# A change to a kernel

A Trainium2 kernel in raw Bass. Each change is traced through the code before it is run; then its result is given, and at the end why.

## The inputs

From the reference program:

~~~python
D_MODEL = 1024
BATCH = 1
SEQ = 512
DEPTH = 2
N_MIXERS = 2
N_REC_LAYERS = (DEPTH + 1) // 2
N_ATT_LAYERS = DEPTH // 2
EPS = 1e-6
D_RNN = D_MODEL
RG_BLOCKS = 4
RG_BW = D_RNN // RG_BLOCKS
CONV_W = 4
RG_C = 8.0
H_ATT = 16
D_QK = 64
D_V = 64
D_LAT = 128
H_IDX = 8
D_IDX = 64
TOPK_MAX = 256
Q_BLOCK = 128
ATT_SCALE = D_QK ** -0.5
IDX_W_SCALE = (H_IDX ** -0.5) * (D_IDX ** -0.5)
ATT_IN_SPLITS = [H_ATT * D_QK,
                 H_ATT * D_QK + D_LAT,
                 H_ATT * D_QK + D_LAT + H_IDX * D_IDX,
                 H_ATT * D_QK + D_LAT + H_IDX * D_IDX + D_IDX]
ATT_IN_DIM = ATT_IN_SPLITS[-1] + H_IDX
NUM_BUCKETS = 32
MAX_DISTANCE = 128
MAX_EXACT = NUM_BUCKETS // 2
D_FF = 4 * D_MODEL
DEPTH_2 = 1
GLA_HEADS = 4
GLA_KEY_DIM = D_MODEL // 2
GLA_VALUE_DIM = D_MODEL
GLA_HEAD_K = GLA_KEY_DIM // GLA_HEADS
GLA_HEAD_V = GLA_VALUE_DIM // GLA_HEADS
GATE_RANK = 16
GATE_NORMALIZER = 16.0
CHUNK = 64
POOL_GROUPS = 4
POOL_WIDTH = D_MODEL // 2
def setup_inputs(seed=0):
    out = dict(first_inputs(seed))
    for name, value in second_inputs(seed + 1).items():
        if name != "x":
            out[name + "_2"] = value
    return out
def setup_inputs(seed=0):
    import zlib
    import numpy as np
    out = dict(_drawn_inputs(seed))
    spreads = {}
    factors = {'rec_b_a': 8.0,
     'rec_b_x': 8.0,
     'att_kv_norm_g': 8.0,
     'rel_bias': 2.812,
     'b_decay_fwd_2': 4.916,
     'b_decay_bwd_2': 4.915,
     'gla_norm_2': 3.555,
     'pool_scale_2': 2.723,
     'norm_ffn_2': 2.672}
    for name, (base, spread) in spreads.items():
        noise = np.random.default_rng([zlib.crc32(name.encode()), seed]).standard_normal(out[name].shape)
        drawn = base * np.exp(spread * noise) if base else spread * noise
        out[name] = __import__('jax').numpy.asarray(drawn.astype(out[name].dtype))
    for name, factor in factors.items():
        out[name] = (out[name] * factor).astype(out[name].dtype)
    return out
~~~

## The kernel

This version passes the check below. Parts that the changes do not touch are left out, as marked.

~~~python
import concourse.bass as bass
from concourse import mybir
from contextlib import ExitStack
import numpy as np
F = mybir.dt.float32
R = mybir.dt.float32r
BF = mybir.dt.bfloat16
U32 = mybir.dt.uint32
ALU = mybir.AluOpType
ACT = mybir.ActivationFunctionType
KB = 1024
S = 512
FG = [(0, 8), (8, 8), (16, 6)]
class Ring:
    def __init__(self, banks, filled, emptied):
        self.banks, self.filled, self.emptied, self.slot = banks, filled, emptied, {}
    def add(self, *labels):
        for label in labels:
            assert label not in self.slot, label
            self.slot[label] = len(self.slot)
# ... lines 21 to 23 left out
    def bank(self, label):
        return self.banks[self.place(label)[0]]
# ... lines 26 to 28 left out
    def full(self, label):
        b, k = self.place(label)
        return self.filled[b], k + 1
    def free(self, label):
        b, k = self.place(label)
        return self.emptied[b], k + 1
    def put(self, label):
        return self.filled[self.place(label)[0]], 1
    def take(self, label):
        return self.emptied[self.place(label)[0]], 1
class Steps:
    def __init__(self, sem):
        self.sem, self.n = sem, 0
    def inc(self):
        self.n += 1
        return self.sem, 1
# ... lines 45 to 57 left out
def program(nc, I, out, scratch):
    ctx = ExitStack()
    def sem(name):
        return ctx.enter_context(nc.semaphore(name))
# ... lines 62 to 73 left out
    X = at("X", o_x, [128, 8, S])
    Ahi = at("Ahi", o_ahi, [128, 8, S], R)
    Alo = at("Alo", o_alo, [128, 8, S], R)
    stage = [at("stage", o_stage + i * 8 * KB, [128, 8, 256]) for i in range(2)]
    whi = [at("whi", o_whi + i * 8 * KB, [128, 8, 256], R) for i in range(2)]
    wlo = [at("wlo", o_wlo + i * 8 * KB, [128, 8, 256], R) for i in range(2)]
# ... lines 80 to 92 left out
    def f32(ap):
        return ap.bitcast(F)
    ident = const("ident", [128, 128])
    identb = const("identb", [128, 128], BF)
    ones = const("ones", [128, 128])
    onesc = const("onesc", [128, 1])
    epsc = const("epsc", [128, 1])
    cols0 = const("cols0", [128, 16])
    cols1 = const("cols1", [128, 128])
    cols2 = const("cols2", [128, 64])
    maskf = const("maskf", [128, 128])
    maskb = const("maskb", [128, 128])
    half = const("half", [128, 16])
    spl = const("spl", [128, 24])
    gnh = const("gnh", [128, 8])
    rtok = const("rtok", [128, 4])
    negb = const("negb", [128, 8])
    gfm = const("gfm", [128, 8])
    oss = const("oss", [128, 8])
    dec = at("dec", o_const + 4 * KB + 512, [128, 2, 8])
    banks = [ctx.enter_context(nc.psum_tensor(f"bank{i}", [128, 512], F)) for i in range(8)]
    ring = Ring(banks[:6], [sem(f"s_full{i}") for i in range(6)], [sem(f"s_free{i}") for i in range(6)])
# ... lines 115 to 128 left out
    r1, r2, nr1, nr2 = {}, {}, 0, 0
# ... lines 130 to 136 left out
    def c0(l, c):
        return cols0[:, 8 * l + c:8 * l + c + 1]
    def c1(name, i=0, n=1):
        return cols1[:, r1[name] + i:r1[name] + i + n]
    def c2(name, i=0, n=1):
        return cols2[:, r2[name] + i:r2[name] + i + n]
    units, u_of, u_end, on_pool = [], {}, {}, set()
    def wpiece(ap, k0, nk, n0, n, dst=0):
        return (slice(0, nk), slice(dst, dst + n), ap[k0 * 128:(k0 + nk) * 128, n0:n0 + n].rearrange("(k p) n -> p k n", p=128))
    def unit(label, *pieces):
        u_of[label] = len(units)
# ... lines 148 to 182 left out
    for label, n0 in ((("Q", 0), Q0), (("K", 0), K0), (("V", 0), V0), (("V", 1), V0 + 256), (("Q", 1), Q0 + 256), (("R", 0), R0),
                      (("K", 1), K0 + 256), (("R", 1), R0 + 256), (("GA", 0), GA0), (("V", 2), V0 + 512), (("R", 2), R0 + 512),
                      (("GA", 1), GA0 + 256), (("V", 3), V0 + 768), (("R", 3), R0 + 768), (("GA", 2), GA0 + 512), (("GA", 3), GA0 + 768)):
# ... lines 186 to 188 left out
    panels(("ya",), I["w_branch_gla_2"][0, :, :], 0, 1024)
    panels(("wo2",), I["w_out_2"][0, :, :], 0, 1024)
    plan_ffn(0)
    for g in range(3):
        if g < 2:
            plan_ffn(g + 1)
# ... lines 195 to 200 stand in the diff
        loaded[u % 2] += 16 * len(pieces)
        t_load.append(loaded[u % 2])
    def blocks(name, n, hook=()):
        for m in range(n):
            ring.add((*name, m))
            if m % 2 == 1 or m == n - 1:
                u_end[(*name, m // 2)] = (*name, m)
            if m == 1:
                ring.add(*hook)
    def pair(unit_label, *labels):
        ring.add(*labels)
        u_end[unit_label] = labels[-1]
    dot_groups = [[("dot", j, h) for h in range(i, i + 4)] for j in (1, 2, 3, 0) for i in (0, 4)]
    def ring_mlp(l):
        blocks(("up", l, 0), 8, [("root", l)])
        for g in range(4):
# ... lines 217 to 224 stand in the diff
    blocks(("gate",), 8)
    blocks(("ro",), 8)
    ring_mlp(0)
    pair("ckw", "c", "kw")
    ring.add("root_a")
    ring.add(("qi", 0), ("qi", 1), "wit", "cn", *dot_groups[0])
    u_end["qi", 0] = ("qi", 1)
    pair(("qi", 1), ("qi", 2), ("qi", 3))
    ring.add(*dot_groups[1], ("gv", 0), ("gv", 1))
    for m in range(8):
# ... lines 235 to 237 left out
        u_end["q", m // 2] = ("q", m)
# ... lines 239 to 257 left out
    for h in range(4):
# ... lines 259 to 268 left out
        u_end[between] = ("r", 1) if h == 0 else ("gz", 2 * (h - 1) + 1)
# ... lines 270 to 273 left out
        elif h < 3:
# ... lines 275 to 277 left out
    blocks(("gb",), 8)
    blocks(("u",), 4)
    for m in range(4):
        ring.add(("ya", m))
        u_end["ya", m // 2] = ("ya", m)
    ring.add(*[("pb", c) for c in range(8)])
    for m in range(4, 8):
        ring.add(("ya", m))
        u_end["ya", m // 2] = ("ya", m)
    blocks(("wo2",), 8)
    def ring_ffn(g):
        for j in range(0, FG[g][1], 2):
            pair(("fg", g, j), ("fg", g, j), ("fg", g, j + 1))
            if g == 0 and j == 0:
                ring.add("root_f")
            pair(("fu", g, j), ("fu", g, j), ("fu", g, j + 1))
    ring_ffn(0)
# ... lines 295 to 302 stand in the diff
    CONST = {name: i + 1 for i, name in enumerate(["ident0", "identb0", "ones", "onesc", "eps", "ident", "identb",
                                                   "maskf0", "maskb0", "maskf1", "masks", "maskb1", "maskb2"])}
    s_ahi, s_alo = sem("s_ahi"), sem("s_alo")
    FILL = {"rec": 0, "mlp0": 8, "att": 16, "mlp1": 24, "gla": 32, "ffn": 40}
    s_sq = sem("s_sq")
    SQ = {"mlp0": 0, "att": 8, "mlp1": 16, "ffn": 24, "out": 32}
    s_rstd = sem("s_rstd")
    RSTD = {"mlp0": 1, "att": 2, "mlp1": 3, "gla": 4, "ffn": 5}
    s_dve, s_act = sem("s_dve_steps"), sem("s_act_steps")
    s_ssq, s_diag, s_vec = sem("s_ssq"), sem("s_diag"), sem("s_vec")
    s_xc, s_xch, s_xcl, s_spl, s_spl2 = sem("s_xc"), sem("s_xch"), sem("s_xcl"), sem("s_spl"), sem("s_spl2")
    s_v, s_dec, s_a2, s_w1, s_r, s_ux, s_scan = (sem(n) for n in ("s_v", "s_dec", "s_a2", "s_w1", "s_r", "s_ux", "s_scan"))
    s_gelu, s_tap = sem("s_gelu"), sem("s_tap")
    s_mix, s_yh, s_yl = sem("s_mix"), sem("s_yh"), sem("s_yl")
    s_q, s_hhi, s_hlo = sem("s_q"), sem("s_hhi"), sem("s_hlo")
    s_uk, s_uv, s_sc, s_oh, s_kk = (sem(n) for n in ("s_uk", "s_uv", "s_sc", "s_oh", "s_kk"))
    s_g = [sem(f"s_g{i}") for i in range(2)]
    s_kkd, s_csq, s_c = (sem(n) for n in ("s_kkd", "s_csq", "s_c"))
    s_pen, s_found = [sem(f"s_pen{j}") for j in range(4)], sem("s_found")
    s_sco = [sem(f"s_sco{j}") for j in range(4)]
    s_rel, s_relp, s_relw = sem("s_rel"), sem("s_relp"), sem("s_relw")
    s_exp, s_rec, s_p, s_pv = (sem(n) for n in ("s_exp", "s_rec", "s_p", "s_pv"))
    s_osh, s_osl = sem("s_osh"), sem("s_osl")
    s_tsa, s_tsp = sem("s_tsa"), sem("s_tsp")
    s_wd, s_wp, s_ic, s_cm = sem("s_wd"), sem("s_wp"), sem("s_ic"), sem("s_cm")
    s_std, s_var, s_x2, s_sz = sem("s_std"), sem("s_var"), sem("s_x2"), sem("s_sz")
    s_abs, s_ln, s_cum, s_ex, s_ke, s_qe, s_xl, s_exl, s_kd = (sem(n) for n in (
        "s_abs", "s_ln", "s_cum", "s_ex", "s_ke", "s_qe", "s_xl", "s_exl", "s_kd"))
    s_st, s_o, s_osq, s_gno, s_gns, s_on, s_o2h, s_o2l = (sem(n) for n in ("s_st", "s_o", "s_osq", "s_gno", "s_gns", "s_on", "s_o2h", "s_o2l"))
# ... lines 332 to 338 stand in the diff
    diag = pool("diag", 20, [128, 4, 128])
    ssq = pool("ssq", 22, [128, 8])
    NT = 94
    sqt, sqa, std, rstd = (pool(n, NT + 2 * i, [128, S]) for i, n in enumerate(("sqt", "sqa", "std", "rstd")))
    gt = [pool("gt", 102 + 2 * i, [128, S]) for i in range(2)]
# ... lines 344 to 351 left out
    Hhi = [pool("Hhi", 32 * i, [128, 8, S], R) for i in range(2)]
    Hlo = [pool("Hlo", 16 + 32 * i, [128, 8, S], R) for i in range(2)]
# ... lines 354 to 380 left out
    sqb, sqt2 = gt
# ... lines 382 to 406 left out
    Y = at("Y", o_ahi, [128, 8, S])
    YT = pool("YT", 64, [128, 4, 1024])
# ... lines 409 to 437 left out
    def sync_program(e):
        def load(u):
            s = u % 2
            if u >= 2:
                e.wait_ge(s_lo[s], u // 2)
            if u == u_of["wo", 2]:
# ... lines 444 to 459 stand in the diff
            e.wait_ge(s_out[j], 16)
        e.wait_ge(s_sc, 16)
    def gpsimd_program(e):
        def lo(u):
            s = u % 2
            nk, n = whole(u)
            e.wait_ge(s_hi, u + 1)
            e.tensor_tensor(lo_of(u)[:, 0:nk, 0:n], stage[s][:, 0:nk, 0:n], f32(hi_of(u)[:, 0:nk, 0:n]), ALU.subtract).then_inc(s_lo[s], 1)
        def square(fill, m, ready):
            n = SQ[fill] + m
            e.wait_ge(*ready)
            if m == 0:
                e.tensor_tensor(sqa[:, :], X[:, m, :], X[:, m, :], ALU.mult).then_inc(s_sq, 1)
            else:
                e.wait_ge(s_sq, n)
                e.tensor_tensor(sqt[:, :], X[:, m, :], X[:, m, :], ALU.mult).then_inc(s_pstep, 1)
                pstep[0] += 1
                e.wait_ge(s_pstep, pstep[0])
                e.tensor_tensor(sqa[:, :], sqa[:, :], sqt[:, :], ALU.add).then_inc(s_sq, 1)
        pstep = [0]
        e.memset(ident[:, :], 0.0).then_inc(s_const, 1)
        e.memset(identb[:, :], 0.0).then_inc(s_const, 1)
        e.memset(ones[:, :], 1.0).then_inc(s_const, 1)
        e.memset(onesc[:, :], 1.0).then_inc(s_const, 1)
        e.memset(epsc[:, :], 1e-6).then_inc(s_const, 1)
# ... lines 485 to 490 left out
        e.dma_start(rows0[:, :], I["norm_mix_g"].rearrange("l (c p) -> (l c) p", p=128)).then_inc(s_v0, 16)
# ... lines 492 to 509 left out
        def relu_squared(l):
            for n in range(32):
                e.wait_ge(*ring.free(("up", l, n // 8, n % 8)))
                if n > 3 or l:
                    e.wait_ge(s_hlo, 32 * l + n - 3)
# ... lines 515 to 520 left out
        e.dma_start(w_uk[:, :, :], I["att_w_uk"][0, :, :, :].rearrange("(c a) d l -> (a d) c l", a=2)).then_inc(s_uk, 16)
        e.dma_start(rb[:, :], I["rel_bias"]).then_inc(s_oh, 16)
        e.dma_start(oh[:, :], I["onehot"]).then_inc(s_oh, 16)
# ... lines 524 to 529 left out
        e.dma_start(w_uv[:, :, :], I["att_w_uv"][0, :, :, :].rearrange("h c v -> c h v")).then_inc(s_uv, 16)
# ... lines 531 to 534 left out
        def add_score(j, h):
            nk = (j + 1) * 128
# ... lines 537 to 540 left out
            e.tensor_tensor(wsl, wsl, rel[h % 4][:, 0:nk], ALU.add).then_inc(s_relp, 1)
# ... lines 542 to 598 left out
        e.dma_start(wdec[0:16, :], I["w_decay_up_fwd_2"][0, :, :]).then_inc(s_wd, 16)
        e.dma_start(wdec[80:96, :], I["w_decay_up_bwd_2"][0, :, :]).then_inc(s_wd, 16)
# ... lines 601 to 616 left out
        e.dma_start(w_pool[:, :, :], I["w_pool_group_2"][0, :, :, :].rearrange("g p n -> p g n")).then_inc(s_wp, 16)
        for m in range(4):
            if m:
                e.wait_ge(s_po, m)
            e.dma_start(invc[:, :], I["invcount"][m:m + 1, :].broadcast_to([128, S])).then_inc(s_ic, 16)
# ... lines 622 to 628 left out
            square("ffn", m, ring.free(("wo2", m)))
        for g in range(3):
            for j in range(FG[g][1]):
                n = fcount[g, j]
                e.wait_ge(*ring.free(("fu", g, j)))
# ... lines 634 to 640 stand in the diff
            sem_, n = ring.before(label)
            if n:
                e.wait_ge(sem_, n)
            return ring.bank(label)
        def take_unit(label):
            u = u_of[label]
            e.wait_ge(s_lo[u % 2], u // 2 + 1)
            return u
        def three(ps, hi, lo, rh, rl, first, last):
            e.matmul(ps, hi, rh, start=first, stop=False)
            e.matmul(ps, hi, rl, start=False, stop=False)
            return e.matmul(ps, lo, rh, start=False, stop=last)
        def product(label, s, c0_, hi, lo, nk=8, k0=0, ka=0, width=128, ready=None, n0=0):
            ps = begin(label)
            for k in range(nk):
                if ready is not None:
                    e.wait_ge(ready, n0 + ka + k + 1)
                i = three(ps[0:width, :], hi_of(s)[:, k0 + k, c0_:c0_ + width], lo_of(s)[:, k0 + k, c0_:c0_ + width],
                          hi[:, ka + k, :], lo[:, ka + k, :], k == 0, k == nk - 1)
# ... lines 660 to 669 stand in the diff
                    hook()
        def transposes(label, parts, ident_=ident):
            ps = begin(label)
            for i, part in enumerate(parts):
                t = e.transpose(ps[:, i * 128:(i + 1) * 128], part, ident_[:, :])
            t.then_inc(*ring.put(label))
        def root(label, fill):
            ps = begin(label)
# ... lines 678 to 690 stand in the diff
            for j in range(4):
                t = e.matmul(ps[:, j * 128:(j + 1) * 128], ones[:, :], diag[:, j, :], start=True, stop=True)
            t.then_inc(*ring.put("root_x"))
# ... lines 694 to 703 stand in the diff
            for g in range(2):
                for j in range(2):
                    product(("ga", n, g, j), s, j * 128, XCh, XCl, nk=2, k0=(n % 2) * 4 + g * 2, ka=2 * n, ready=s_xcl if g == 0 and j == 0 else None)
        gemm(("gate",), 8, Ahi, Alo, None, 0)
        for half in range(2):
            for m in range(4):
                if half == 0 and m % 2 == 0:
                    s = take_unit(("ro", m // 2))
                s = u_of["ro", m // 2]
                ps = ring.bank(("ro", m)) if half else begin(("ro", m))
                for k in range(4 * half, 4 * half + 4):
                    if m == 0:
                        e.wait_ge(s_yl, k + 1)
                    i = three(ps[:, :], hi_of(s)[:, k, m % 2 * 128:m % 2 * 128 + 128], lo_of(s)[:, k, m % 2 * 128:m % 2 * 128 + 128],
                              YSh[:, k, :], YSl[:, k, :], k == 0, k == 7)
                if half:
                    i.then_inc(*ring.put(("ro", m)))
        gemm(("ro",), 4, YSh, YSl, None, 0, first=4)
        def mlp(l):
            gemm(("up", l, 0), 8, Ahi, Alo, s_alo, FILL[f"mlp{l}"], hook=lambda: root(("root", l), f"mlp{l}"))
            for g in range(4):
                if g < 3:
                    gemm(("up", l, g + 1), 8, Ahi, Alo, None, 0)
                gemm(("dn", l, g), 8, Hhi[g % 2], Hlo[g % 2], s_hlo, 32 * l + 8 * g)
# ... lines 728 to 735 left out
        ps = begin("wit")
# ... lines 737 to 739 left out
        t.then_inc(*ring.put("wit"))
        ps = begin("cn")
        e.wait_ge(s_csq, 1)
        e.matmul(ps[:, :], ones[:, :], cvar[:, :], start=True, stop=True).then_inc(*ring.put("cn"))
        def dots_of(group):
            for label in group:
                _, j, h = label
                nk, p0 = (j + 1) * 128, (h % 2) * 64
                ps = begin(label)
                e.wait_ge(*ring.free(("qi", h // 2)))
                e.matmul(ps[:, 0:nk], qi[p0:p0 + 64, h // 2, j * 128:(j + 1) * 128], kk[p0:p0 + 64, 0:nk],
                         start=True, stop=True).then_inc(*ring.put(label))
# ... lines 752 to 758 left out
        for i in range(2):
            ps = begin(("gv", i))
            e.matmul(ps[0:16, 0:320], rb[:, :], oh[:, i * 320:(i + 1) * 320], start=True, stop=True).then_inc(*ring.put(("gv", i)))
# ... lines 762 to 774 left out
        for c in range(8):
            ps = begin(("K", c))
            e.matmul(ps[:, :], ukT[:, c, :], cT[:, :], start=True, stop=True).then_inc(*ring.put(("K", c)))
        def values_of(j, i):
# ... lines 779 to 781 left out
            e.matmul(ps[:, :], cT[:, j * 128:(j + 1) * 128], w_uv[:, 8 * i:8 * i + 8, :].rearrange("p h v -> p (h v)"),
                     start=True, stop=True).then_inc(*ring.put(("val", j, i)))
        def logits(t):
            j = tiles[2 * t][0]
            nk = (j + 1) * 128
# ... lines 787 to 796 left out
            for i in (2 * t, 2 * t + 1):
                e.matmul(ring.bank(("s", i))[:, 0:nk], identb[:, :], pen[:, wk_off[j]:wk_off[j] + nk], start=False, stop=True).then_inc(*ring.put(("s", i)))
# ... lines 799 to 851 left out
        ps = begin("ss")
        e.wait_ge(s_tsp, 14)
        e.matmul(ps[:, :], ones[:, :], sqa[:, :], start=True, stop=True).then_inc(*ring.put("ss"))
        ps = begin("ss2")
# ... lines 856 to 859 left out
        ps = begin("rt")
# ... lines 861 to 880 left out
        def scores(h):
            for d in range(2):
# ... lines 883 to 887 left out
                t.then_inc(*ring.put(("sc", h, d)))
# ... lines 889 to 891 left out
        def states(h, g):
            for d in range(2):
# ... lines 894 to 897 left out
                for par in range(2):
# ... lines 899 to 902 left out
                    t.then_inc(*ring.put(("kv", h, g, d, par)))
# ... lines 904 to 952 left out
        s = take_unit(("GA", 3))
        product(("gz", 6), s, 0, Ahi, Alo)
        product(("gz", 7), s, 128, Ahi, Alo)
        turn_outputs(3)
        gemm(("gb",), 8, Ahi, Alo, None, 0)
        gemm(("u",), 4, Ahi, Alo, None, 0)
        gemm(("ya",), 4, O2h, O2l, s_o2l, 0)
        e.wait_ge(s_wp, 16)
        for c in range(8):
            ps = begin(("pb", c))
            e.wait_ge(s_po, c // 2 + 1)
            e.matmul(ps[:, :], w_pool[:, c // 2, (c % 2) * 128:(c % 2 + 1) * 128], pooled[:, c // 2, :], start=True, stop=True).then_inc(*ring.put(("pb", c)))
        gemm(("ya",), 4, O2h, O2l, None, 0, first=4)
        gemm(("wo2",), 8, MGh, MGl, s_mgl, 0)
        def ffn_up(g):
            for j in range(0, FG[g][1], 2):
                s = take_unit(("fg", g, j))
                product(("fg", g, j), s, 0, Ahi, Alo, ready=s_alo if g == 0 and j == 0 else None, n0=FILL["ffn"])
                product(("fg", g, j + 1), s, 128, Ahi, Alo)
                if g == 0 and j == 0:
                    root("root_f", "ffn")
                s = take_unit(("fu", g, j))
# ... lines 975 to 999 stand in the diff
            s = u % 2
            nk, n = whole(u)
            e.wait_ge(s_w[s], t_load[u])
            if u >= 2:
                e.wait_ge(*ring.full(ends[u - 2]))
            e.activation(hi_of(u)[:, 0:nk, 0:n], stage[s][:, 0:nk, 0:n], ACT.Copy).then_inc(s_hi, 1)
        def scaled_hi(m, gc):
            e.activation(Ahi[:, m, :], X[:, m, :], ACT.Identity, scale=gc).then_inc(s_ahi, 1)
# ... lines 1008 to 1025 stand in the diff
        for j in range(4):
            if j:
                e.wait_ge(s_ssq, j)
            e.activation(xsq[:, :], xtok[:, j, :], ACT.Square, accum_out=ssq[:, j:j + 1]).then_inc(s_ssq, 1)
        e.wait_ge(s_ssq, 4)
        e.wait_ge(s_const, CONST["eps"])
        e.activation(ssq[:, 4:8], ssq[:, 0:4], ACT.Sqrt, bias=epsc[:, 0:1], scale=1.0 / 1024).then_inc(s_ssq, 1)
        hi(2)
        def first_tap(m):
            e.wait_ge(*ring.free(("xr", m)))
            e.activation(XC[:, m, :], pads[m % 3][:, 0:S], ACT.Identity, scale=c1("convw", m), bias=c1("convb", m)).then_inc(s_tap, 1)
        e.wait_ge(*ring.free("v1"))
        e.activation(spl[:, 16:24], c1("lam", 0, 8), ACT.Abs).then_inc(s_spl, 1)
        e.wait_ge(s_spl, 1)
        e.activation(spl[:, 16:24], spl[:, 16:24], ACT.Exp, scale=-1.0).then_inc(s_spl, 1)
# ... lines 1041 to 1043 left out
        for m in range(8):
# ... lines 1045 to 1049 left out
            e.activation(XCh[:, m, :], XC[:, m, :], ACT.Copy).then_inc(s_xch, 1)
        def gates(n):
            for g in range(2):
                for j in range(2):
                    c, label = 2 * n + j, ("ga", n, g, j)
                    e.wait_ge(*ring.full(label))
                    if g == 0:
                        e.activation(TR[:, c, :], ring.bank(label)[:, :], ACT.Tanh, bias=half[:, c:c + 1], scale=0.5).then_inc(*ring.take(label))
                    else:
                        if c > 1:
                            e.wait_ge(s_v, c - 1)
                        e.activation(tmp[c % 2][:, :], ring.bank(label)[:, :], ACT.Tanh, bias=half[:, 8 + c:9 + c], scale=0.5).then_inc(*ring.take(label))
        def decay(c):
# ... lines 1063 to 1065 left out
            e.activation(tmp[2 + c % 2][:, :], TR[:, c, :], ACT.Tanh, bias=spl[:, 8 + c:9 + c], scale=spl[:, 8 + c:9 + c]).then_inc(s_dec, 1)
            e.wait_ge(s_dec, 2 * c + 1)
            e.activation(TR[:, c, :], TR[:, c, :], ACT.Exp, bias=spl[:, c:c + 1], scale=spl[:, c:c + 1]).then_inc(s_dec, 1)
# ... lines 1069 to 1071 left out
        def y_high(c):
            e.wait_ge(s_mix, c + 1)
            e.activation(YSh[:, c, :], XC[:, c, :], ACT.Copy).then_inc(s_yh, 1)
# ... lines 1075 to 1087 left out
        for c in range(8):
            e.wait_ge(s_w1, c + 1)
            e.activation(U[:, c, :], U[:, c, :], ACT.Sqrt, scale=0.25).then_inc(s_r, 1)
# ... lines 1091 to 1146 left out
        def weighted(group):
            for n, label in enumerate(group):
                _, j, h = label
                nk = (j + 1) * 128
# ... lines 1151 to 1302 left out
        def out_hi(h):
            for c in (2 * h, 2 * h + 1):
                e.wait_ge(*ring.free(("on", h, c - 2 * h)))
                e.activation(O2h[:, c, :], QK[:, c, :], ACT.Copy).then_inc(s_o2h, 1)
# ... lines 1307 to 1343 left out
        for what, m in product_order(8):
            if what == "w" and m:
                hi(u_of["gb", m] + 1)
            if what == "e":
                e.wait_ge(*ring.free(("gb", m)))
                e.activation(M[:, m, :], rr[m % 2][:, :], ACT.Tanh, scale=0.5).then_inc(s_m, 1)
# ... lines 1350 to 1353 left out
        for c in range(8):
            e.wait_ge(*ring.free(("pb", c)))
            e.activation(M[:, c, :], M[:, c, :], ACT.Identity, scale=c2("psc", c)).then_inc(s_m2, 1)
        def merged(m):
            e.wait_ge(s_mg, m + 1)
            e.activation(MGh[:, m, :], TA[:, m, :], ACT.Copy, scale=0.5).then_inc(s_mgh, 1)
# ... lines 1360 to 1372 left out
        def ffn_up(g):
            for j in range(0, FG[g][1], 2):
                hi(u_of["fg", g, j] + 1)
                if g == 0 and j == 0:
                    std_of("root_f", 1024)
                for i in range(2):
                    n = fcount[g, j + i]
                    e.wait_ge(*ring.free(("fg", g, j + i)))
                    e.activation(ft[n % 4][:, :], fg[n % 4][:, :], ACT.Tanh, scale=0.5).then_inc(s_ft, 1)
                hi(u_of["fu", g, j] + 1)
                for i in range(2):
                    n = fcount[g, j + i]
                    e.wait_ge(s_fu, n + 1)
                    if j + i == 0 and g:
                        e.wait_ge(*(ring.full(("wo2", 7)) if g < 2 else ring.full(("fd", 0, 7))))
                    e.activation(Hhi[g % 2][:, j + i, :], fu[n % 4][:, :], ACT.Copy).then_inc(s_hhi, 1)
        ffn_up(0)
        for g in range(3):
            if g < 2:
                ffn_up(g + 1)
            for what, m in product_order(8):
                if what == "w" and u_of["fd", g, m] + 1 < len(units):
                    hi(u_of["fd", g, m] + 1)
                if what == "e" and g == 2:
                    e.wait_ge(*ring.free(("fd", g, m)))
# ... lines 1398 to 1403 stand in the diff
        for j in range(4):
            label = ("y", 1, j)
            e.wait_ge(*ring.full(label))
            e.activation(YT[:, j, 512:1024], ring.bank(label)[:, :], ACT.Copy, scale=rtok[:, j:j + 1]).then_inc(*ring.take(label))
    def vector_program(e):
        st = Steps(s_dve)
        def lo(u):
# ... lines 1411 to 1413 left out
            nk, n = whole(u)
            e.wait_ge(s_hi, u + 1)
            e.tensor_tensor(lo_of(u)[:, 0:nk, 0:n], stage[s][:, 0:nk, 0:n], f32(hi_of(u)[:, 0:nk, 0:n]), ALU.subtract).then_inc(s_lo[s], 1)
        def scaled_lo(fill, m, gc):
            e.wait_ge(s_ahi, FILL[fill] + m + 1)
            e.scalar_tensor_tensor(Alo[:, m, :], X[:, m, :], gc, f32(Ahi[:, m, :]), ALU.mult, ALU.subtract).then_inc(s_alo, 1)
        def add_x(label, m):
            e.wait_ge(*ring.full(label))
            e.tensor_tensor(X[:, m, :], X[:, m, :], ring.bank(label)[:, :], ALU.add).then_inc(*ring.take(label))
        def scale_out(dst, label):
            e.wait_ge(*ring.full(label))
            e.tensor_tensor(dst, ring.bank(label)[0:dst.shape[0], :], rstd[0:dst.shape[0], :], ALU.mult).then_inc(*ring.take(label))
        def root(label, fill):
# ... lines 1427 to 1445 stand in the diff
        e.reciprocal(ssq[:, 0:4], ssq[:, 4:8]).then_inc(*st.inc())
        e.wait_ge(*st.now())
        e.wait_ge(s_const, CONST["ident"])
        for j in range(4):
            e.tensor_scalar(diag[:, j, :], ident[:, :], ssq[:, j:j + 1], None, ALU.mult).then_inc(s_diag, 1)
        e.wait_ge(*ring.full("root_x"))
# ... lines 1452 to 1464 stand in the diff
        e.wait_ge(*ring.full(("x", 3, 1)))
        e.wait_ge(*ring.free("root_x"))
        def shifted(m):
            if m > 2:
                e.wait_ge(s_xc, m - 2)
            scale_out(pads[m % 3][:, 3:3 + S], ("xr", m))
        lo(1)
        shifted(0)
        for m in range(8):
            p, x = pads[m % 3], XC[:, m, :]
            if m < 7:
# ... lines 1476 to 1481 stand in the diff
                e.wait_ge(s_spl, 3)
                e.tensor_tensor(spl[:, 16:24], spl[:, 16:24], spl[:, 0:8], ALU.subtract).then_inc(*st.inc())
                e.wait_ge(*st.now())
                e.tensor_scalar(spl[:, 8:16], spl[:, 16:24], 4.0, None, ALU.mult).then_inc(s_spl2, 1)
                e.tensor_scalar(spl[:, 0:8], spl[:, 16:24], -4.0, None, ALU.mult).then_inc(s_spl2, 1)
            e.wait_ge(*ring.free(("xr", m)))
            e.wait_ge(s_tap, m + 1)
            for k in range(1, 4):
                i = e.scalar_tensor_tensor(x, p[:, k:k + S], c1("convw", 8 * k + m), x, ALU.mult, ALU.add)
                i.then_inc(*(st.inc() if k < 3 else (s_xc, 1)))
                if k < 3:
                    e.wait_ge(*st.now())
# ... lines 1494 to 1520 left out
        def y_low(*blocks_):
            for c in blocks_:
                e.wait_ge(s_yh, c + 1)
                e.tensor_tensor(YSl[:, c, :], XC[:, c, :], f32(YSh[:, c, :]), ALU.subtract).then_inc(s_yl, 1)
# ... lines 1525 to 1622 left out
        def score(j, h):
            nk = (j + 1) * 128
# ... lines 1625 to 1638 left out
        def rounds():
            for j in (1, 2, 3):
                nk = (j + 1) * 128
# ... lines 1642 to 1658 left out
        def soften(i):
            j, h = tiles[i]
            nk = (j + 1) * 128
# ... lines 1662 to 1880 left out
        for what, m in product_order(4):
            if what == "w":
                lo(u_of["u", m] + 1)
            if what == "e":
# ... lines 1885 to 1888 left out
                while n < 2 << m:
                    dst = us[0] if src is not us[0] else us[1]
                    e.tensor_tensor(dst[:, 8:16 + S], src[:, 8:16 + S], src[:, 8 + n:16 + S + n], ALU.add).then_inc(*st.inc())
                    e.wait_ge(*st.now())
# ... lines 1893 to 1895 left out
                e.tensor_tensor(pooled[:, m, :], src[:, s0:s0 + S], invc[:, :], ALU.mult).then_inc(*st.inc())
                e.wait_ge(*st.now())
                e.tensor_tensor(pooled[:, m, :], pooled[:, m, :], up[:, W:W + S], ALU.subtract).then_inc(s_po, 1)
        def branch(m):
# ... lines 1900 to 1902 left out
            e.scalar_tensor_tensor(TA[:, m, :], TA[:, m, :], 1.0, ring.bank(label)[:, :], ALU.add, ALU.mult).then_inc(*ring.take(label))
        def merged_lo(m):
            e.wait_ge(s_mgh, m + 1)
            e.scalar_tensor_tensor(MGl[:, m, :], TA[:, m, :], 0.5, f32(MGh[:, m, :]), ALU.mult, ALU.subtract).then_inc(s_mgl, 1)
# ... lines 1907 to 1910 left out
        for c in range(8):
# ... lines 1912 to 1914 left out
            e.scalar_tensor_tensor(M[:, c, :], M[:, c, :], 1.0, ring.bank(label)[:, :], ALU.add, ALU.mult).then_inc(*ring.take(label))
# ... lines 1916 to 1930 left out
        def ffn_up(g):
            for j in range(0, FG[g][1], 2):
                lo(u_of["fg", g, j] + 1)
                if g == 0 and j == 0:
                    root("root_f", "ffn")
                    e.wait_ge(*ring.full(("wo2", 7)))
                for i in range(2):
                    n = fcount[g, j + i]
                    if n > 3:
                        e.wait_ge(s_hlo, 64 + n - 3)
                    scale_out(fg[n % 4][:, :], ("fg", g, j + i))
                    e.wait_ge(s_ft, n + 1)
                    e.scalar_tensor_tensor(fg[n % 4][:, :], ft[n % 4][:, :], 1.0, fg[n % 4][:, :], ALU.add, ALU.mult).then_inc(s_fgate, 1)
                lo(u_of["fu", g, j] + 1)
                for i in range(2):
                    n, label = fcount[g, j + i], ("fu", g, j + i)
                    e.wait_ge(*ring.full(label))
                    e.scalar_tensor_tensor(fu[n % 4][:, :], ring.bank(label)[:, :], 0.5, rstd[:, :], ALU.mult, ALU.mult).then_inc(*ring.take(label))
                    e.wait_ge(s_hhi, 64 + n + 1)
                    e.tensor_tensor(Hlo[g % 2][:, j + i, :], fu[n % 4][:, :], f32(Hhi[g % 2][:, j + i, :]), ALU.subtract).then_inc(s_hlo, 1)
        ffn_up(0)
        for g in range(3):
            if g < 2:
                ffn_up(g + 1)
            for what, m in product_order(8):
                if what == "w" and u_of["fd", g, m] + 1 < len(units):
# ... lines 1957 to 1969 stand in the diff
    tensor_program(nc.tensor)
    scalar_program(nc.scalar)
    vector_program(nc.vector)
    ctx.close()
# ... lines 1974 to 2006 left out
~~~

## The check

Each version is built for the chip and then run in the instruction-level simulator with its race detector on. The run must end, and the outputs must be finite and agree with the reference within bounds. A version can fail by a data race, a semaphore race, a deadlock, NaN or inf, wrong values, a read of memory that it has not written, or a refusal by the build. The simulator fills memory that was never written with NaN and refuses most reads of bytes that still belong to an earlier tile.

## Change 1, to the kernel above

~~~diff
--- before.py
+++ after.py
@@ -195,6 +195,7 @@
         panels(("fd", g), fout, 0, 1024, *FG[g])
     s_w = [sem("s_load0"), sem("s_load1")]
     s_load_a, s_hi_a, s_lo_a = sem("s_load_a"), sem("s_hi_a"), sem("s_lo_a")
+    s_ahi_a, s_alo_a = sem("s_ahi_a"), sem("s_alo_a")
     s_hi, s_lo = sem("s_hi"), [sem("s_lo0"), sem("s_lo1")]
     loaded, t_load = [0, 0], []
     for u, pieces in enumerate(units):
@@ -217,8 +218,10 @@
             if g < 3:
                 blocks(("up", l, g + 1), 8)
             blocks(("dn", l, g), 8)
-    ring.add(*[("x", j, g) for j in range(4) for g in range(2)], "v0")
-    blocks(("xr",), 8, ["root_x", "v1", "v2"])
+    ring.add(("x", 0, 0), ("x", 0, 1), "v0", ("x", 1, 0), ("x", 1, 1), ("x", 2, 0), ("x", 2, 1), ("xr", 0), ("x", 3, 0), ("x", 3, 1), ("xr", 1),
+             "root_x", "v1", ("xr", 2), ("xr", 3), "v2", *[("xr", m) for m in range(4, 8)])
+    for m in range(4):
+        u_end["xr", m] = ("xr", 2 * m + 1)
     for n in range(4):
         ring.add(*[("ga", n, g, j) for g in range(2) for j in range(2)])
         u_end["ga", n // 2 * 2] = ("ga", n, 1, 1)
@@ -295,8 +298,10 @@
     for g in range(3):
         if g < 2:
             ring_ffn(g + 1)
-        blocks(("fd", g), 8)
-    ring.add(*[("y", 0, j) for j in range(4)], "rt2", *[("y", 1, j) for j in range(4)])
+            blocks(("fd", g), 8)
+    blocks(("fd", 2), 7)
+    ring.add(*[("y", 0, j) for j in range(4)], ("fd", 2, 7), *[("y", 1, j) for j in range(4)], "rt2")
+    u_end["fd", 2, 3] = ("fd", 2, 7)
     ends = [u_end[label] for label, u in sorted(u_of.items(), key=lambda x: x[1])]
     s_v0, s_v1, s_v2, s_xin = sem("s_v0"), sem("s_v1"), sem("s_v2"), [sem(f"s_xin{b}") for b in range(4)]
     s_const = sem("s_const")
@@ -332,7 +337,7 @@
     s_rth, s_sr, s_ta, s_m, s_uz, s_po = (sem(n) for n in ("s_rth", "s_sr", "s_ta", "s_m", "s_uz", "s_po"))
     s_m2, s_mg, s_mgh, s_mgl = (sem(n) for n in ("s_m2", "s_mg", "s_mgh", "s_mgl"))
     s_ft, s_fgate, s_fu = sem("s_ft"), sem("s_fgate"), sem("s_fu")
-    s_y, s_rtok = sem("s_y"), sem("s_rtok")
+    s_y, s_rtok, s_sq7, s_yt = sem("s_y"), sem("s_rtok"), sem("s_sq7"), sem("s_yt")
     s_out = [sem(f"s_out{j}") for j in range(4)]
     xtok = pool("xtok", 0, [128, 4, 1024])
     xsq = pool("xsq", 16, [128, 1024])
@@ -444,16 +449,17 @@
                 e.wait_ge(*ring.full(("t", 63)))
             for k, n, src in units[u]:
                 e.dma_start(stage[s][:, k, n], src).then_inc(s_w[s], 16)
+        xin = I["x"].rearrange("o (b p) n -> p (o b) n", p=128)
+        e.dma_start(xtok[:, 0, :], xin[:, 0, :]).then_inc(s_xin[0], 16)
         e.dma_start(stage[0][:, :, 0:128], units[0][0][2][:, :, 0:128]).then_inc(s_load_a, 16)
-        xin = I["x"].rearrange("o (b p) n -> p (o b) n", p=128)
-        for b in range(4):
+        for b in range(1, 4):
             e.dma_start(xtok[:, b, :], xin[:, b, :]).then_inc(s_xin[b], 16)
         e.dma_start(stage[0][:, :, 128:256], units[0][0][2][:, :, 128:256]).then_inc(s_w[0], 16)
         for u in range(1, len(units)):
             load(u)
         oview = out.rearrange("o (b p) n -> p (o b) n", p=128)
         for j in range(4):
-            e.wait_ge(*ring.free(("y", 0, j)))
+            e.wait_ge(s_yt, j + 1)
             e.wait_ge(*ring.free(("y", 1, j)))
             e.dma_start(oview[:, j, :], YT[:, j, :]).then_inc(s_out[j], 16)
         for j in range(4):
@@ -634,7 +640,7 @@
                 e.wait_ge(s_fgate, n + 1)
                 e.tensor_tensor(fu[n % 4][:, :], fu[n % 4][:, :], fg[n % 4][:, :], ALU.mult).then_inc(s_fu, 1)
         e.wait_ge(*ring.free("root_f"))
-        for m in range(8):
+        for m in range(7):
             square("out", m, ring.free(("fd", 2, m)))
     def tensor_program(e):
         def begin(label):
@@ -660,10 +666,7 @@
             i.then_inc(*ring.put(label))
         def gemm(name, n, hi, lo, ready, n0, nk=8, hook=None, first=0):
             for m in range(first, first + n):
-                if name == ("xr",) and m == 0:
-                    s = 0
-                    e.wait_ge(s_lo_a, 1)
-                elif m % 2 == 0 or name == ("xr",) and m == 1:
+                if m % 2 == 0:
                     s = take_unit((*name, m // 2))
                 product((*name, m), s, m % 2 * 128, hi, lo, nk=nk, ready=ready if m == first else None, n0=n0)
                 if m == 1 and hook:
@@ -678,13 +681,16 @@
             e.wait_ge(s_sq, SQ[fill] + 8)
             e.matmul(ps[:, :], ones[:, :], sqa[:, :], start=True, stop=True).then_inc(*ring.put(label))
         e.wait_ge(s_const, CONST["ident"])
-        for j in range(4):
+        def turn_x(j):
             e.wait_ge(s_xin[j], 16)
             for g in range(2):
                 transposes(("x", j, g), [xtok[:, j, (4 * g + c) * 128:(4 * g + c + 1) * 128] for c in range(4)])
+        turn_x(0)
         e.wait_ge(s_v0, 16)
         ps = begin("v0")
         e.transpose(ps[:, 0:16], rows0[:, :], ident[0:16, 0:16]).then_inc(*ring.put("v0"))
+        turn_x(1)
+        turn_x(2)
         def first_root():
             ps = begin("root_x")
             e.wait_ge(s_diag, 4)
@@ -694,10 +700,31 @@
             ps = begin("v1")
             e.wait_ge(s_v1, 16 * len(small1))
             e.transpose(ps[:, 0:nr1], rows1[0:nr1, :], ident[0:nr1, 0:nr1]).then_inc(*ring.put("v1"))
+        def other_columns():
             ps = begin("v2")
             e.wait_ge(s_v2, 16 * len(small2))
             e.transpose(ps[:, 0:nr2], rows2[0:nr2, :], ident[0:nr2, 0:nr2]).then_inc(*ring.put("v2"))
-        gemm(("xr",), 8, Ahi, Alo, s_alo, FILL["rec"], hook=first_root)
+        def first_product(m, half):
+            cols = slice(256 * half, 256 * half + 256)
+            ps = ring.bank(("xr", m)) if half else begin(("xr", m))
+            for k in range(8):
+                if m == 0:
+                    e.wait_ge(s_alo if half else s_alo_a, k + 1)
+                i = three(ps[:, cols], whi[0][:, k, m * 128:(m + 1) * 128], wlo[0][:, k, m * 128:(m + 1) * 128], Ahi[:, k, cols], Alo[:, k, cols], k == 0, k == 7)
+                if m == 0 and half == 0 and k == 3:
+                    turn_x(3)
+            if half:
+                i.then_inc(*ring.put(("xr", m)))
+        e.wait_ge(s_lo_a, 1)
+        first_product(0, 0)
+        first_product(0, 1)
+        take_unit(("xr", 0))
+        first_product(1, 0)
+        first_product(1, 1)
+        first_root()
+        gemm(("xr",), 2, Ahi, Alo, None, 0, first=2)
+        other_columns()
+        gemm(("xr",), 4, Ahi, Alo, None, 0, first=4)
         for n in range(4):
             if n % 2 == 0:
                 s = take_unit(("ga", n))
@@ -975,25 +1002,32 @@
                 product(("fu", g, j), s, 0, Ahi, Alo)
                 product(("fu", g, j + 1), s, 128, Ahi, Alo)
         ffn_up(0)
-        for g in range(3):
-            if g < 2:
-                ffn_up(g + 1)
+        for g in range(2):
+            ffn_up(g + 1)
             gemm(("fd", g), 8, Hhi[g % 2], Hlo[g % 2], s_hlo, 64 + FG[g][0], nk=FG[g][1])
-        def turn_y(g, j):
-            ps = begin(("y", g, j))
+        gemm(("fd", 2), 7, Hhi[0], Hlo[0], s_hlo, 64 + FG[2][0], nk=FG[2][1])
+        for j in range(4):
+            ps = begin(("y", 0, j))
             for c in range(4):
-                e.wait_ge(s_y, 4 * g + c + 1)
-                t = e.transpose(ps[:, c * 128:(c + 1) * 128], Y[:, 4 * g + c, j * 128:(j + 1) * 128], ident[:, :])
-            t.then_inc(*ring.put(("y", g, j)))
+                e.wait_ge(s_y, c + 1)
+                t = e.transpose(ps[:, c * 128:(c + 1) * 128], Y[:, c, j * 128:(j + 1) * 128], ident[:, :])
+            t.then_inc(*ring.put(("y", 0, j)))
+        product(("fd", 2, 7), u_of["fd", 2, 3], 128, Hhi[0], Hlo[0], nk=FG[2][1])
+        for c in range(4, 7):
+            for j in range(4):
+                ps = begin(("y", 1, j)) if c == 4 else ring.bank(("y", 1, j))
+                e.wait_ge(s_y, c + 1)
+                e.transpose(ps[:, (c - 4) * 128:(c - 3) * 128], Y[:, c, j * 128:(j + 1) * 128], ident[:, :])
+        ps = begin("rt2")
+        e.wait_ge(s_sq, SQ["out"] + 7)
+        e.wait_ge(s_sq7, 1)
         for j in range(4):
-            turn_y(0, j)
-        ps = begin("rt2")
-        e.wait_ge(s_sq, SQ["out"] + 8)
+            e.matmul(ps[:, j:j + 1], sqa[:, j * 128:(j + 1) * 128], ones[:, 0:1], start=True, stop=False)
+            t = e.matmul(ps[:, j:j + 1], sqb[:, j * 128:(j + 1) * 128], ones[:, 0:1], start=False, stop=True)
+        t.then_inc(*ring.put("rt2"))
+        e.wait_ge(s_y, 8)
         for j in range(4):
-            t = e.matmul(ps[:, j:j + 1], sqa[:, j * 128:(j + 1) * 128], ones[:, 0:1], start=True, stop=True)
-        t.then_inc(*ring.put("rt2"))
-        for j in range(4):
-            turn_y(1, j)
+            e.transpose(ring.bank(("y", 1, j))[:, 384:512], Y[:, 7, j * 128:(j + 1) * 128], ident[:, :]).then_inc(*ring.put(("y", 1, j)))
     def scalar_program(e):
         st = Steps(s_act)
         def hi(u):
@@ -1008,18 +1042,26 @@
         def std_of(label, n):
             e.wait_ge(*ring.full(label))
             e.activation(std[:, :], ring.bank(label)[:, :], ACT.Sqrt, bias=epsc[:, 0:1], scale=1.0 / n).then_inc(*ring.take(label))
-        e.wait_ge(s_load_a, 16)
-        e.activation(whi[0][:, :, 0:128], stage[0][:, :, 0:128], ACT.Copy).then_inc(s_hi_a, 1)
-        for j in range(4):
+        def copy_x(j):
             label = ("x", j, 0)
             e.wait_ge(*ring.full(label))
             e.activation(X[:, 0:4, j * 128:(j + 1) * 128], ring.bank(label)[:, :].rearrange("p (c t) -> p c t", c=4), ACT.Copy).then_inc(*ring.take(label))
+        def first_hi(half):
+            cols = slice(256 * half, 256 * half + 256)
+            for g in range(2):
+                for j in (2 * half, 2 * half + 1):
+                    e.wait_ge(*ring.free(("x", j, g)))
+                for c in range(4 * g, 4 * g + 4):
+                    e.activation(Ahi[:, c, cols], X[:, c, cols], ACT.Identity, scale=c0(0, c)).then_inc(s_ahi if half else s_ahi_a, 1)
+        copy_x(0)
+        e.wait_ge(s_load_a, 16)
+        e.activation(whi[0][:, :, 0:128], stage[0][:, :, 0:128], ACT.Copy).then_inc(s_hi_a, 1)
+        copy_x(1)
         e.wait_ge(*ring.free("v0"))
-        for g in range(2):
-            for j in range(4):
-                e.wait_ge(*ring.free(("x", j, g)))
-            for c in range(4 * g, 4 * g + 4):
-                scaled_hi(c, c0(0, c))
+        first_hi(0)
+        copy_x(2)
+        copy_x(3)
+        first_hi(1)
         e.wait_ge(s_w[0], 16)
         e.activation(whi[0][:, :, 128:256], stage[0][:, :, 128:256], ACT.Copy).then_inc(s_hi, 1)
         hi(1)
@@ -1398,6 +1440,12 @@
                     if m == 0:
                         e.wait_ge(*ring.full(("fu", 2, 5)))
                     e.activation(Y[:, m, :], X[:, m, :], ACT.Identity, scale=c2("fin2", m)).then_inc(s_y, 1)
+                    if m == 6:
+                        for j in range(4):
+                            label = ("y", 0, j)
+                            e.wait_ge(*ring.full(label))
+                            e.activation(YT[:, j, 0:512], ring.bank(label)[:, :], ACT.Copy).then_inc(*ring.take(label))
+                        e.activation(oss[:, 7:8], epsc[:, 0:1], ACT.Sqrt).then_inc(*st.inc())
         e.wait_ge(*ring.full("rt2"))
         e.activation(rtok[:, :], ring.bank("rt2")[:, 0:4], ACT.Sqrt, bias=epsc[:, 0:1], scale=1.0 / 1024).then_inc(*ring.take("rt2"))
         e.wait_ge(s_rtok, 1)
@@ -1427,19 +1475,28 @@
             e.wait_ge(*ring.free(label))
             e.reciprocal(rstd[:, :], std[:, :]).then_inc(s_rstd, 1)
             e.wait_ge(s_rstd, RSTD[fill])
-        e.wait_ge(s_hi_a, 1)
-        e.tensor_tensor(wlo[0][:, :, 0:128], stage[0][:, :, 0:128], f32(whi[0][:, :, 0:128]), ALU.subtract).then_inc(s_lo_a, 1)
-        for j in range(4):
+        def copy_x(j):
             label = ("x", j, 1)
             e.wait_ge(*ring.full(label))
             e.tensor_copy(X[:, 4:8, j * 128:(j + 1) * 128], ring.bank(label)[:, :].rearrange("p (c t) -> p c t", c=4)).then_inc(*ring.take(label))
+        def first_lo(half):
+            cols = slice(256 * half, 256 * half + 256)
+            for c in range(8):
+                e.wait_ge(s_ahi if half else s_ahi_a, c + 1)
+                e.scalar_tensor_tensor(Alo[:, c, cols], X[:, c, cols], c0(0, c), f32(Ahi[:, c, cols]), ALU.mult, ALU.subtract).then_inc(s_alo if half else s_alo_a, 1)
+        copy_x(0)
         e.wait_ge(*ring.full("v0"))
         e.tensor_copy(cols0[:, :], ring.bank("v0")[:, 0:16]).then_inc(*ring.take("v0"))
+        e.wait_ge(s_hi_a, 1)
+        e.tensor_tensor(wlo[0][:, :, 0:128], stage[0][:, :, 0:128], f32(whi[0][:, :, 0:128]), ALU.subtract).then_inc(s_lo_a, 1)
+        copy_x(1)
+        e.wait_ge(*ring.free("v0"))
+        first_lo(0)
+        copy_x(2)
+        copy_x(3)
+        first_lo(1)
         for i in range(3):
             e.memset(pads[i][:, 0:3], 0.0).then_inc(*st.inc())
-        e.wait_ge(*ring.free("v0"))
-        for c in range(8):
-            scaled_lo("rec", c, c0(0, c))
         e.wait_ge(s_hi, 1)
         e.tensor_tensor(wlo[0][:, :, 128:256], stage[0][:, :, 128:256], f32(whi[0][:, :, 128:256]), ALU.subtract).then_inc(s_lo[0], 1)
         e.wait_ge(s_ssq, 5)
@@ -1452,13 +1509,8 @@
         e.tensor_copy(rstd[:, :], ring.bank("root_x")[:, :]).then_inc(*ring.take("root_x"))
         e.wait_ge(*ring.full("v1"))
         e.tensor_copy(cols1[:, 0:nr1], ring.bank("v1")[:, 0:nr1]).then_inc(*ring.take("v1"))
-        e.wait_ge(*ring.full("v2"))
-        e.tensor_copy(cols2[:, 0:nr2], ring.bank("v2")[:, 0:nr2]).then_inc(*ring.take("v2"))
         e.wait_ge(*ring.free("v1"))
         e.tensor_scalar(half[:, 0:16], cols1[:, r1["b_a"]:r1["b_a"] + 16], 0.5, None, ALU.mult).then_inc(s_vec, 1)
-        e.wait_ge(*ring.free("v2"))
-        e.tensor_scalar(gnh[:, :], c2("gln", 0, 8), 0.5, None, ALU.mult).then_inc(s_vec, 1)
-        e.tensor_copy(negb[:, :], c2("bdf", 0, 8)).then_inc(s_vec, 1)
         def xc_low(m):
             e.wait_ge(s_xch, m + 1)
             e.tensor_tensor(XCl[:, m, :], XC[:, m, :], f32(XCh[:, m, :]), ALU.subtract).then_inc(s_xcl, 1)
@@ -1476,6 +1528,12 @@
                 shifted(m + 1)
             if m:
                 xc_low(m - 1)
+            if m == 3:
+                e.wait_ge(*ring.full("v2"))
+                e.tensor_copy(cols2[:, 0:nr2], ring.bank("v2")[:, 0:nr2]).then_inc(*ring.take("v2"))
+                e.wait_ge(*ring.free("v2"))
+                e.tensor_scalar(gnh[:, :], c2("gln", 0, 8), 0.5, None, ALU.mult).then_inc(s_vec, 1)
+                e.tensor_copy(negb[:, :], c2("bdf", 0, 8)).then_inc(s_vec, 1)
             if m == 2:
                 e.tensor_scalar(spl[:, 0:8], c1("lam", 0, 8), 0.0, None, ALU.min).then_inc(*st.inc())
                 e.wait_ge(*st.now())
@@ -1957,13 +2015,14 @@
                     lo(u_of["fd", g, m] + 1)
                 if what == "e":
                     add_x(("fd", g, m), m)
+        e.wait_ge(*ring.free(("fd", 2, 7)))
+        e.tensor_tensor(sqb[:, :], X[:, 7, :], X[:, 7, :], ALU.mult).then_inc(s_sq7, 1)
         e.wait_ge(*ring.free("rt2"))
         e.reciprocal(rtok[:, :], rtok[:, :]).then_inc(s_rtok, 1)
         e.wait_ge(s_rtok, 1)
         for j in range(4):
-            label = ("y", 0, j)
-            e.wait_ge(*ring.full(label))
-            e.tensor_scalar(YT[:, j, 0:512], ring.bank(label)[:, :], rtok[:, j:j + 1], None, ALU.mult).then_inc(*ring.take(label))
+            e.wait_ge(*ring.free(("y", 0, j)))
+            e.tensor_scalar(YT[:, j, 0:512], YT[:, j, 0:512], rtok[:, j:j + 1], None, ALU.mult).then_inc(s_yt, 1)
     s_pstep, s_decf = sem("s_pstep"), sem("s_decf")
     sync_program(nc.sync)
     gpsimd_program(nc.gpsimd)
~~~

### Trace

1. The hunks in order.
 - New semaphores `s_ahi_a`, `s_alo_a`.
 - Ring order at the start interleaves x, v0, xr, root_x, v1, v2; `u_end["xr", m]` is set by hand.
 - Ring order at the end: seven `("fd",2)`, four `("y",0)`, `("fd",2,7)`, four `("y",1)`, `rt2`.
 - New `s_sq7`, `s_yt`.
 - Sync loads `xtok[:,0]` first; each store waits on `s_yt`.
 - GpSimd squares only m 0..6.
 - Tensor: `turn_x`, halved products for xr 0 and 1, v2 apart, tail reordered, `rt2` takes sqa plus sqb.
 - Scalar: `copy_x`, `first_hi`; early copies of y0 into YT; a Sqrt into `oss[:,7:8]`.
 - Vector: `copy_x`, `first_lo`, v2 copy at m == 3, sqb, in-place scaling of YT.

2. Does the first ring order equal the issue order? The slots are x00 0, x01 1, v0 2, x10 3, x11 4, x20 5, x21 6, xr0 7, x30 8, x31 9, xr1 10, root_x 11, v1 12, xr2 13, xr3 14, v2 15, xr4..xr7 16..19. Tensor runs `turn_x(0)`, v0, `turn_x(1)`, `turn_x(2)`, begin xr0, `turn_x(3)` after k == 3, xr1, `first_root()` (root_x, v1), xr2, xr3, `other_columns()`, xr4..7. These are identical. The old order also used 20 slots, so the slots from "ga" on do not move.

3. Can those begins deadlock? The placement lines are left out; six banks in rotation is taken from `banks[:6]`.
 - x21 (bank 0) needs x00 free: scalar's first action.
 - xr0 (bank 1) needs x01: vector's first action.
 - x30 needs v0, which vector takes before waiting on `s_hi_a`.
 - x31 needs x10 and xr1 needs x11: the `copy_x(1)` calls, both before the half-0 products.
 - root_x needs x20 and v1 needs x21: the `copy_x(2)` calls.
 Scalar's `first_hi(0)` needs v0 and x 0, 1 free; vector's `first_lo(0)` needs only `s_ahi_a`. Tensor's `turn_x(3)` comes after `s_alo_a >= 4`, which does not depend on x3. Half 1 needs `s_alo`, produced after both `copy_x(3)`. No cycle results.

4. Are the halves of X, Ahi and Alo ordered? For half 0, cols 0:256 hold tokens of j = 0, 1; scalar waits `ring.free(("x", j, g))` for exactly those. Vector reads X[:, c, cols] after `s_ahi_a >= c+1`, so its own copies are covered through scalar's wait. Half 1 takes j = 2, 3 the same way. `s_ahi` and `s_alo` still gain 8 each, matching `"mlp0": 8`. Vector's read of cols0 follows `ring.free("v0")`.

5. Does starting half 1 in the xr0 bank damage half 0? The Trainium skill's PSUM page says the first matmul clears the written bits of the whole bank, not data. Half 0 has finished at k == 7 before half 1 starts, and nothing adds to columns 0:256 again. The transposes of `turn_x(3)` in mid-group use banks 2 and 3, not bank 1. The only put for xr0 is on the last matmul of half 1.

6. Weights: xr0 reads columns 0:128 after `s_lo_a`. Does xr1 see 128:256? `take_unit(("xr", 0))` waits `s_lo[0] >= 1`, the increment of the second subtract. `hi(2)` overwrites whi[0] only after `ends[0]` = xr1 is full. Vector makes that second subtract before `s_ssq`, so `hi(2)`, issued later by scalar, can be met. xr2 then takes unit 1, whose `lo(1)` needs scalar's `hi(1)`, issued earlier. root_x needs `s_diag`, made after scalar's ssq work, which precedes `hi(2)`.

7. The loads: `s_xin[b]` remains one semaphore per block, and `s_load_a` and `s_w[0]` are separate; reordering the issues merges no counts. The pad memsets now follow `copy_x(3)` and still precede `shifted(0)`.

8. v2 moved to m == 3. At that point vector has just passed `shifted(4)`, needing xr4, which tensor issues after v2; so v2 is already issued. xr4 needs xr1's bank, freed by `shifted(1)`. Slot 21 needs v2 free, which comes at m == 3 without any "ga" result. The order of `s_vec` increments stays half, gnh, negb. Scalar's lines 1041 to 1049 are left out; the printed scalar lines need no cols2 there.

9. The tail ring, with fd20 as offset 0: y00..y03 are 7..10, fd27 is 11, y10..y13 are 12..15, rt2 is 16. The predecessors six back are fd21..fd24, fd25, fd26, y00, y01, y02, y03. Tensor begins in that order. y11 needs y00 freed by scalar at m == 6; scalar there waits on y00 full, needing `s_y` 4, already reached. rt2 needs y03 freed in the same loop. Scalar's later m == 7 event needs fd27, which tensor issued before any y1 begin. No loop closes. `u_end["fd",2,3]` is overwritten with fd27, and unit (2,3) is taken at m = 6; `product` gets its index directly.

10. Sum of squares: GpSimd covers m 0..6, leaving `s_sq` at 32 + 7 = 39, the wait used. Vector's sqb follows `ring.free(("fd", 2, 7))`, its own completed add; `s_sq7 >= 1` guards tensor. Is the accumulation broken by `start=True` for each j in one bank? Each column's start and add are adjacent, so the next start clears the bits of finished columns only. All eight squares are included once.

11. Are sqb (pool 102) and YT (pool 64..80) free of live data? The addresses of ft, fg, fu are not printed. Still, their last uses feed Hhi and Hlo for g = 2; scalar writes YT after vector freed fd26, whose product required `s_hlo`, and sqb comes later. Hhi and Hlo lie in 0..64, so fd27 reading them does not meet YT. The Sqrt into `oss[:,7:8]` reads epsc, has no later reader shown, and only increments scalar's step semaphore.

12. y1: columns 0:384 come from c = 4..6 (`s_y` 5..7) and 384:512 from c = 7 after `s_y >= 8`, with one put each on the last transpose. The Trainium skill's TensorE page says matmuls complete in program order, so that put covers the earlier three. The transposes do not accumulate over one another's columns.

13. YT: scalar writes 0:512 raw; vector waits `ring.free(("y", 0, j))` and `s_rtok`, multiplies in place and increments `s_yt`. Scalar's y1 copies touch 512:1024. Sync waits `s_yt >= j+1` and y1 free. Could the y0 free wait be met by a y1 release? Those banks are refilled only after the y0 release, so the threshold is reached by that release itself. Both halves carry one factor rtok.

14. No fault was found on the printed lines. The riskiest access is `first_lo(0)` together with the half-0 product while x2 and x3 are in flight; the per-block `ring.free(("x", j, g))` waits and `s_alo_a` close it. What remains is unseen aliasing and scalar's hidden lines near v2. The forecast is that the version passes.

Verdict before the run: it passes the check (chance of passing: 87 in 100).

### Result

The version passed the check.

## Why change 1 passed

A near version deadlocked:

~~~text
DeadlockException: Deadlock detected!
simulate(): machine quiescent with 16 timeline(s) still parked — deadlock:
  Core 0: DVE waits for PE, PE waits for ACT, ACT waits for DVE.
  Core 0: DVE is stuck at I-12979 (TensorCopy, k
~~~

From that version to this one:

~~~diff
--- before.py
+++ after.py
@@ -220,5 +220,5 @@
             blocks(("dn", l, g), 8)
     ring.add(("x", 0, 0), ("x", 0, 1), "v0", ("x", 1, 0), ("x", 1, 1), ("x", 2, 0), ("x", 2, 1), ("xr", 0), ("x", 3, 0), ("x", 3, 1), ("xr", 1),
-             "root_x", "v1", "v2", *[("xr", m) for m in range(2, 8)])
+             "root_x", "v1", ("xr", 2), ("xr", 3), "v2", *[("xr", m) for m in range(4, 8)])
     for m in range(4):
         u_end["xr", m] = ("xr", 2 * m + 1)
@@ -701,4 +701,5 @@
             e.wait_ge(s_v1, 16 * len(small1))
             e.transpose(ps[:, 0:nr1], rows1[0:nr1, :], ident[0:nr1, 0:nr1]).then_inc(*ring.put("v1"))
+        def other_columns():
             ps = begin("v2")
             e.wait_ge(s_v2, 16 * len(small2))
@@ -722,5 +723,7 @@
         first_product(1, 1)
         first_root()
-        gemm(("xr",), 6, Ahi, Alo, None, 0, first=2)
+        gemm(("xr",), 2, Ahi, Alo, None, 0, first=2)
+        other_columns()
+        gemm(("xr",), 4, Ahi, Alo, None, 0, first=4)
         for n in range(4):
             if n % 2 == 0:
@@ -1507,11 +1510,6 @@
         e.wait_ge(*ring.full("v1"))
         e.tensor_copy(cols1[:, 0:nr1], ring.bank("v1")[:, 0:nr1]).then_inc(*ring.take("v1"))
-        e.wait_ge(*ring.full("v2"))
-        e.tensor_copy(cols2[:, 0:nr2], ring.bank("v2")[:, 0:nr2]).then_inc(*ring.take("v2"))
         e.wait_ge(*ring.free("v1"))
         e.tensor_scalar(half[:, 0:16], cols1[:, r1["b_a"]:r1["b_a"] + 16], 0.5, None, ALU.mult).then_inc(s_vec, 1)
-        e.wait_ge(*ring.free("v2"))
-        e.tensor_scalar(gnh[:, :], c2("gln", 0, 8), 0.5, None, ALU.mult).then_inc(s_vec, 1)
-        e.tensor_copy(negb[:, :], c2("bdf", 0, 8)).then_inc(s_vec, 1)
         def xc_low(m):
             e.wait_ge(s_xch, m + 1)
@@ -1531,4 +1529,10 @@
             if m:
                 xc_low(m - 1)
+            if m == 3:
+                e.wait_ge(*ring.full("v2"))
+                e.tensor_copy(cols2[:, 0:nr2], ring.bank("v2")[:, 0:nr2]).then_inc(*ring.take("v2"))
+                e.wait_ge(*ring.free("v2"))
+                e.tensor_scalar(gnh[:, :], c2("gln", 0, 8), 0.5, None, ALU.mult).then_inc(s_vec, 1)
+                e.tensor_copy(negb[:, :], c2("bdf", 0, 8)).then_inc(s_vec, 1)
             if m == 2:
                 e.tensor_scalar(spl[:, 0:8], c1("lam", 0, 8), 0.0, None, ALU.min).then_inc(*st.inc())
~~~

The easiest place to break is the `v2` transpose, moved in among the first products. With six banks in rotation (the lines of `place` and `before` are left out), `v2` has slot 15, bank 3, and follows `("x", 3, 1)`, slot 9, which vector frees in `copy_x(3)`. `("xr", 2)`, slot 13, follows `("xr", 0)`, slot 7, freed in `shifted(0)`. Vector waits for `v2` only at `m == 3`, after `shifted(4)` has needed `("xr", 4)`, which tensor issues after `other_columns()`.

The near version had `v2` at slot 13, so its `begin("v2")` waited until vector freed `("xr", 0)`. That release is in `shifted(0)`, but vector stood earlier, at `e.wait_ge(*ring.full("v2"))`, whose guarded instruction is a `tensor_copy`. Vector waited for tensor and tensor for vector.

The message's stuck TensorCopy and "DVE waits for PE" fit; it is likely the `v2` copy. Its "PE waits for ACT" does not match the printed release, which is vector's. "ACT waits for DVE" fits `first_tap`, which waits for `("xr", 0)` to be freed.

The deciding rule comes from the code: a bank may be reused only after a release that its reader can reach without the new contents. The same waits would stall a chip too (not run).

The trace in hindsight. The forecast was right. Step 8 decided it: reaching `shifted(4)` needs `("xr", 4)`, which tensor issues after `v2`, so the wait on `v2` can be met. Step 3, though, lists bank predecessors only up to `v1`. It does not name those of `("xr", 2)`, `("xr", 3)` and `v2`, which are `("xr", 0)`, `("x", 3, 0)` and `("x", 3, 1)`, and this is where the near version hung. Step 14 picked another access as the riskiest. Steps 3 and 9 rest on the left-out rotation, step 11 on unprinted addresses, and step 8 on scalar lines not printed. The pass settles these doubts for the simulator, not for a chip.

To carry over. When a bank ring is reordered, name the previous holder of each moved label's bank and check that the engine freeing it reaches that release before it waits for the new label.
